# A change to a kernel

A Trainium2 kernel in raw Bass. Each change is traced through the code before it is run; then its result is given, and at the end why.

## The inputs

From the reference program:

~~~python
D_MODEL = 1024
BATCH = 1
SEQ = 512
DEPTH = 1
CHUNK = 64
QBLK = 128
A_QBLK = CHUNK
HEAD_DIM = 64
A_HEADS = 8
A_DIM = A_HEADS * HEAD_DIM
IDX_HEADS = 8
IDX_DIM = 64
TOPK_MAX = 256
B_HEADS = 8
B_DIM = B_HEADS * HEAD_DIM
C_HEADS = 4
C_HEAD_DIM = 128
C_DIM = C_HEADS * C_HEAD_DIM
N_MEM = 256
N_BRANCH = 3
D_FF = ((8 * D_MODEL // 3 + 255) // 256) * 256
REL_BUCKETS = 32
REL_MAX_DIST = 128
EPS = 1e-6
SPLIT_SIZES = (A_DIM, A_DIM, A_DIM, IDX_HEADS * IDX_DIM, IDX_DIM, IDX_HEADS,
               B_DIM, B_DIM, B_DIM, C_DIM, N_BRANCH * D_MODEL)
N_IN = sum(SPLIT_SIZES)
DEPTH_2 = 2
N_A = DEPTH_2 // 2
N_B = DEPTH_2 - N_A
PLE_DIM = 256
ROPE_THETA = 10000.0
A_HEADS_2 = 4
A_DQK = 128
A_DV = 256
A_QK = A_HEADS_2 * A_DQK
A_VW = A_HEADS_2 * A_DV
A_CONV = 4
A_CHUNK = 64
A_COLS = 2 * A_QK + 3 * A_VW + 2 * A_HEADS_2
B_KV_HEADS = 4
B_HD = 128
DILATED_GROUPS = ((128, 1), (512, 4), (2048, 16))
B_GROUPS = len(DILATED_GROUPS)
B_QW = B_GROUPS * B_KV_HEADS * B_HD
def setup_inputs(seed=0):
    out = dict(first_inputs(seed))
    for name, value in second_inputs(seed + 1).items():
        if name != "x":
            out[name + "_2"] = value
    return out
def setup_inputs(seed=0):
    import zlib
    import numpy as np
    out = dict(_drawn_inputs(seed))
    spreads = {}
    factors = {'b_gate': 8.0,
     'g_mem': 8.0,
     'g_mix_post': 3.319,
     'g_ffn_pre': 3.147,
     'g_ffn_post': 4.719,
     'hnorm_a_2': 3.598,
     'norm_kv_2': 8.0,
     'knorm_2': 8.0,
     'norm_b_2': 8.0,
     'qnorm_b_2': 8.0,
     'ple_norm_2': 7.307}
    for name, (base, spread) in spreads.items():
        noise = np.random.default_rng([zlib.crc32(name.encode()), seed]).standard_normal(out[name].shape)
        drawn = base * np.exp(spread * noise) if base else spread * noise
        out[name] = __import__('jax').numpy.asarray(drawn.astype(out[name].dtype))
    for name, factor in factors.items():
        out[name] = (out[name] * factor).astype(out[name].dtype)
    return out
~~~

## The kernel

This version passes the check below. Parts that the changes do not touch are left out, as marked.

~~~python
from contextlib import ExitStack
import math
import numpy as np
import concourse.bass as bass
from concourse import mybir
F32 = mybir.dt.float32
F32R = mybir.dt.float32r
ALU = mybir.AluOpType
ACT = mybir.ActivationFunctionType
AX_X = mybir.AxisListType.X
ds = bass.ds
P = 128
S = 512
# ... lines 14 to 74 left out
ROW_AT = [0, 128, 384, 768]
def constants():
    p, f = np.arange(P)[:, None], np.arange(P)[None, :]
    sq = np.zeros((P, len(SQ), P), np.float32)
    sq[:, SQ["ident"]] = p == f
    sq[:, SQ["ntri"]] = -1.0 * (p >= f)
    sq[:, SQ["nones"]] = -1.0
    sq[:, SQ["bmask"]] = p < f
    sq[:, SQ["mmask"]] = np.where(p <= f, 0.0, NEG)
    sq[:, SQ["adm"]] = np.where((p < 64) & (f >= 64), FILL, 0.0)
    rel = (np.arange(SPAN) - 511).astype(np.int32)
    n = np.abs(rel)
    ratio = np.log(np.maximum(n, 1).astype(np.float32) / np.float32(8)) / np.float32(math.log(16)) * np.float32(8)
    large = np.minimum(8 + ratio.astype(np.float32).astype(np.int32), 15)
    bucket = np.where(rel > 0, 16, 0) + np.where(n < 8, n, large)
    onehot = (np.arange(BUCKETS)[:, None] == bucket[None, ::-1]).astype(np.float32)
    inv = np.float32(10000.0) ** (-np.arange(0, 128, 2, dtype=np.float32) / np.float32(128))
    ang = np.arange(S, dtype=np.float32)[:, None] * inv[None, :]
    rope = np.stack([np.cos(ang), np.sin(ang)], 1).astype(np.float32)
    q, k = p, np.arange(4 * P)[None, :] - 3 * P
    dil = np.zeros((P, 256 + 512 + 512), np.float32)
    dist = q - k
    dil[:, 0:256] = np.where((dist >= 0) & (dist <= 128), 0.0, NEG)[:, 256:]
    for i, r in ((0, 4), (1, 16)):
        dil[:, 256 + 512 * i:768 + 512 * i] = np.where((dist >= 0) & (dist % r == 0), 0.0, NEG)
    pick = np.zeros((4, 4, P), np.float32)
    for h in range(4):
        pick[h, h] = 1.0
    return {"c_sq": sq.reshape(P, -1), "c_onehot": onehot, "c_rope": rope, "c_dil": dil,
            "c_pick": pick.reshape(4, -1)}
def head_and_tile(n):
    return 2 * (n // 8) + n % 2, n % 8 // 2
N_VEC = 12
LAG_T, LAG_OUT = 3, 4
BESIDE_C = [("iq", 0, 0, 5), ("iq", 1, 5, 8), ("aqk", 0, 13, 7)]
BESIDE_A = [("bqk", s, 8 * s, 8) for s in range(4)]
SCORE_STEPS = [6, 7, 8, 9, 10, 11, 14, 15, 16, 17, 18, 19]
IK_W = 72
def in_step(beside, step):
    return [(stage, s, b, k) for stage, s, first, steps in beside for b in range(2) for k in range(KD)
            if first + (KD * b + k) * steps // (2 * KD) == step]
def slabs_begun(beside, step):
    return [p[:2] for p in in_step(beside, step - 1) if p[2:] == (0, 0)]
def slabs_finished(beside, step):
    return [p[:2] for p in in_step(beside, step - 1) if p[2:] == (1, KD - 1)]
def score_pairs(step):
    return [(j, j // 3, 1 + j % 3) for j, at_step in enumerate(SCORE_STEPS) if at_step == step]
def score_bank(j):
    return 2 if j < 6 else 0
def word_of(u):
    return 4 * (u % 4)
def at(base, i, o, unroll=2):
    return base + o + unroll * i, (base + o) % 2, (base + o) // 2 + unroll // 2 * i
def over_slabs(eng, stage, body, first=0, count=None, unroll=2):
    n = COUNT[stage] - first if count is None else count
    full = n // unroll if n > unroll else 0
    if full:
        with eng.Fori(0, full) as i:
            for s in range(unroll):
                body(i, first + s, first + s + unroll * i)
    for s in range(full * unroll, n):
        body(0, first + s, first + s)
def build(nc, A):
    ctx = ExitStack()
    with ctx:
        _program(nc, A, ctx)
def _program(nc, A, ctx):
    SB0 = 16512
    ARENA = 115
    def place(name, kib, words, dtype=F32, parts=P):
        return nc.alloc_sbuf_tensor_at(name, [parts, words], dtype, offset=SB0 + int(kib * 1024))
    def arena(name, kib, words, dtype=F32, parts=P):
        return place(name, ARENA + kib, words, dtype, parts)
    def sem(name):
        return ctx.enter_context(nc.semaphore(name))
    resid = place("resid", 0, NT * D)
    R3 = resid[:].rearrange("p (t d) -> p t d", t=NT)
    raw = place("raw", 16, 2 * SLAB)
    w_hi = place("w_hi", 32, 2 * SLAB, F32R)
    w_lo = place("w_lo", 48, 2 * SLAB, F32R)
# ... lines 155 to 161 stand in the diff
    col = place("col", 112.5, V_ROWS)
    SMALL = [113.0]
    def small(name, words):
        t = place(name, SMALL[0], words)
        SMALL[0] += -(-words * 4 // 32) * 32 / 1024
        assert SMALL[0] <= ARENA
        return t
    NN = len(NORMS)
    sumsq = small("sumsq", NN * NT * 4)
    meansq = small("meansq", NN * NT)
    rstd = small("rstd", NN * NT)
    half_neg = small("half_neg", 16)
    iw = small("iw", NT * 8)
    negmax = small("negmax", 16)
    total = small("total", 16)
    inverse = small("inverse", 16)
    gate_bias = small("gate_bias", 2)
    a_col = small("a_col", 16)
    em_col = small("em_col", 16)
    den = small("den", 16)
    den_inv = small("den_inv", 16)
    head_ss = small("head_ss", 16)
    head_ms = small("head_ms", 16)
    head_rs = small("head_rs", 16)
    top8 = small("top8", 24)
    def const(name):
        return sq[:, SQ[name] * P:(SQ[name] + 1) * P]
    ROW = NT * D
    junk = arena("junk", 88, D)
    xs = arena("xs", 0, ROW)
    xs_mem = arena("xs_mem", 40, 2 * D)
    mem_rows = arena("mem_rows", 32, 2 * D)
    vec_rows = arena("vec_rows", 48, P)
    memT_hi = arena("memT_hi", 72, KD * N_MEM, F32R)
    memT_lo = arena("memT_lo", 80, KD * N_MEM, F32R)
    cqT = arena("cqT", 0, 4 * S)
    yc_hi, yc_lo = arena("yc_hi", 0, 4 * S, F32R), arena("yc_lo", 8, 4 * S, F32R)
    mkT, mv = arena("mkT", 64, 4 * N_MEM), arena("mv", 68, 2 * HALF)
    iqT, ikT = arena("iqT", 16, 4 * S), arena("ikT", 24, S)
    relu = arena("relu", 74, 4 * S)
    iw_row = arena("iw_row", 26, S, parts=8)
    masks, work = arena("masks", 48, PACK), arena("work", 53, PACK)
    bqkT = arena("bqkT", 16, 8 * S)
    yb_hi, yb_lo = arena("yb_hi", 16, 4 * S, F32R), arena("yb_lo", 24, 4 * S, F32R)
    bv = arena("bv", 64, NT * HALF)
    stick_a = [arena(f"stick_a{n}", k, PACK) for n, k in enumerate((72, 82, 48, 53))]
    sp_raw, sp_hi, sp_lo = arena("sp_raw", 77, PACK), arena("sp_hi", 87, PACK, F32R), arena("sp_lo", 58, PACK, F32R)
    sums_r = place("sums_r", 103.5, 2 * P, F32R)
    aqkT = arena("aqkT", 32, 8 * S)
    ya_hi, ya_lo = arena("ya_hi", 32, 4 * S, F32R), arena("ya_lo", 40, 4 * S, F32R)
    av = arena("av", 58, NT * HALF)
    onehot = arena("onehot", 54, SPAN, parts=BUCKETS)
    rel_sb = arena("rel_sb", 57, 8, parts=BUCKETS)
    bias_row = arena("bias_row", 60, SPAN, parts=8)
    bias = arena("bias", 66, 8 * S)
    offset = [arena(f"offset{a}", 53 + 2 * a, S) for a in range(2)]
    prob = [arena(f"prob{a}", 82 + 2 * a, S) for a in range(4)]
    probT = [place(f"probT{a}", 99.5 + 2 * a, S) for a in range(2)]
    merged_hi, merged_lo = arena("merged_hi", 48, KD * S, F32R), arena("merged_lo", 64, KD * S, F32R)
    gate = [arena(f"gate{a}", 80 + 2 * a, S) for a in range(2)]
    term, summed = arena("term", 84, S), arena("summed", 86, S)
    rows_out = arena("rows_out", 0, ROW)
    f_hi, f_lo = arena("f_hi", 0, NF * S, F32R), arena("f_lo", 44, NF * S, F32R)
    ff_sig, ff_prod = arena("ff_sig", 88, S), arena("ff_prod", 90, S)
    y_hi, y_lo = [ya_hi, yb_hi, yc_hi], [ya_lo, yb_lo, yc_lo]
    qk2T = arena("qk2T", 0, KD * S)
    V1W = 257
    v1 = arena("v1", 16, NT * 4 * V1W)
    o2, z2 = arena("o2", 33, ROW), arena("z2", 49, ROW)
    conv = [arena(f"conv{a}", 65 + 2 * a, S) for a in range(2)]
    convsig = [arena(f"convsig{a}", 69 + 2 * a, S) for a in range(2)]
    decay = [arena("decay0", 65, PACK), place("decay1", 80, PACK)]
    wts = [arena("wts0", 70, PACK), place("wts1", 85, PACK)]
    rows4 = [arena(n, 75 + 2 * i, S, parts=4) for i, n in enumerate(["i_row", "f_row", "nf_row", "a_row", "m_row", "em_row"])]
    i_row, f_row, nf_row, a_row, m_row, em_row = rows4
    y2_hi, y2_lo = arena("y2_hi", 0, KD * S, F32R), arena("y2_lo", 65, KD * S, F32R)
    ple_proj, ple_gate = arena("ple_proj", 33, ROW), arena("ple_gate", 49, ROW)
    p_rows = place("p_rows", 64, NT * 256)
    pT_hi, pT_lo = place("pT_hi", 68, 2 * S, F32R), place("pT_lo", 72, 2 * S, F32R)
    hk_hi, hk_lo = arena("hk_hi", 0, KD * S, F32R), arena("hk_lo", 16, KD * S, F32R)
# ... lines 242 to 252 left out
    prob3T = [place(f"prob3T{a}", 80 + 2 * a, S) for a in range(2)]
    prob_y = place("prob_y", 84, S)
    y3_hi, y3_lo = place("y3_hi", 64, 4 * S, F32R), place("y3_lo", 72, 4 * S, F32R)
    banks = ctx.enter_context(nc.psum_tensor("banks", [P, 8, 512], F32))
# ... lines 257 to 305 left out
    def diagonals(buf):
        return [buf[:, 0:1024].rearrange("p (t c) -> p t c", t=2)[:, :, 0:P],
                buf[:, TILE_AT[3]:TILE_AT[3] + 2 * P].rearrange("p (t c) -> p t c", t=2)]
# ... lines 309 to 404 left out
    def _(pool):
# ... lines 406 to 441 left out
        def keep_causal(buf, done, strict):
            for part in diagonals(buf):
# ... lines 444 to 517 left out
        for step in range(16):
# ... lines 519 to 521 left out
            buf = prob3[u % 4]
            pool.wait_ge(at_exp, u + 1)
            pool.tensor_tensor(buf[:, S:S + n], buf[:, S:S + n], buf[:, S + n:S + 2 * n], ALU.add).then_inc(w_sum, 1)
            pool.wait_ge(w_sum, 2 * step + 1)
            pool.tensor_tensor(buf[:, S + n - n0:S + n], buf[:, S + n - n0:S + n], buf[:, S - n0:S], ALU.add).then_inc(w_sum, 1)
# ... lines 527 to 530 left out
    def _(pe):
# ... lines 532 to 568 left out
        def rows_of(buf):
            return lambda t: buf[:, t * D:(t + 1) * D]
# ... lines 571 to 1037 left out
    def _(act):
# ... lines 1039 to 1119 left out
        def exponents(u, buf, n):
            act.wait_ge(at_neg, u + 1)
            act.activation(buf[:, 0:n], buf[:, 0:n], ACT.Exp, bias=negmax[:, word_of(u):word_of(u) + 1], scale=-1.0,
# ... lines 1123 to 1194 left out
        act.dma_start(bias[:].rearrange("p (h j) -> p h j", h=8), bass.AP(scratch, 1, [[1, P], [SPAN, 8], [1, S]])).then_inc(ld_bias, 16)
# ... lines 1196 to 1249 left out
        act.dma_start(dil[:], A["c_dil"]).then_inc(ld_late, 16)
# ... lines 1251 to 1441 left out
        for step in range(16 + LAG_OUT):
# ... lines 1443 to 1445 left out
            if step < 16:
                u = U_D + step
                n = (step % 4 + 1) * P
                buf = prob3[u % 4]
                b = word_of(u)
                packed = buf[:, S - min(n, 256):S + 2 * n]
# ... lines 1452 to 1457 left out
    def _(dve):
# ... lines 1459 to 1510 left out
        def normalise(u, buf, n):
# ... lines 1512 to 1514 left out
            dve.tensor_scalar(buf[:, 0:n], buf[:, 0:n], inverse[:, b:b + 1], None, ALU.mult).then_inc(at_norm, 1)
# ... lines 1516 to 1818 left out
            for t in range(NT):
                wait_tile(dve, plain_stage, t)
                ins = dve.tensor_copy(ple_proj[:, t * D + 512:(t + 1) * D], banks[:, 2 * t + 1, :])
            ins.then_inc(ev_v, 1)
            transposed_lo(g_name, KD, V_GAIN[g_name], h_hi, h_lo)
            dve.wait_ge(ev_v, EV_V[plain_stage] + 1)
            gates, proj = (b[:].rearrange("p (t d) -> p t d", t=NT) for b in (ple_gate, ple_proj))
            for j in range(2 * NT):
                t, c = j % NT, slice(512 * (j // NT), 512 * (j // NT) + 512)
                if j == NT and gate_stage == "pg0":
                    transposed_lo("kv3", 4, V_GAIN["kv3"], hk_hi, hk_lo)
                dve.wait_ge(ev_a, EV_A[gate_stage] + j + 1)
                link(dve.tensor_tensor(gates[:, t, c], gates[:, t, c], proj[:, t, c], ALU.mult))
                dve.tensor_tensor(R3[:, t, c], R3[:, t, c], gates[:, t, c], ALU.add).then_inc(r_cols, 1)
        gated_addition("wout2", "g0", "pg0", "pp0")
        dve.wait_ge(r_cols, 8)
        kv_root = mean_squares("kv3")
        transposed_lo("kv3", KD, V_GAIN["kv3"], hk_hi, hk_lo, first=4)
        scaled_rows("kv3", kv_root, resid, xs_b)
        def rope_tables(gain):
            cos_sin = rope[:].rearrange("p (t s c) -> p t s c", t=NT, s=2)
            gains = gain_row[:, gain:gain + P].rearrange("p (s c) -> p s c", s=2)
            gc, gs = (b[:].rearrange("p (t s c) -> p t s c", t=NT, s=2) for b in (rope_gc, rope_gs))
            for half in range(2):
                cos, sin = cos_sin[:, :, 0, :], cos_sin[:, :, 1, :]
                own, other = (gains[:, s, :].unsqueeze(1).broadcast_to([P, NT, 64]) for s in (half, 1 - half))
                dve.tensor_tensor(gc[:, :, half, :], cos, own, ALU.mult)
                ins = dve.scalar_tensor_tensor(out=gs[:, :, half, :], in0=sin, scalar=1.0 if half else -1.0, in1=other,
                                               op0=ALU.mult, op1=ALU.mult)
            link(ins)
        def rope_rows(group):
            dst = k3 if group == 0 else q3[group - 1]
            half = 0 if group == 0 else (group + 1) % 2
            for t in range(NT):
                bank, turned = banks[:, 4 * half + t, :], rope_u[t % 2]
                x = bank.rearrange("p (h c) -> p h c", h=4)
                u = turned[:].rearrange("p (h c) -> p h c", h=4)
                gc = rope_gc[:, t * P:(t + 1) * P].unsqueeze(1).broadcast_to([P, 4, P])
                gs = [rope_gs[:, t * P + 64 * k:t * P + 64 * k + 64].unsqueeze(1).broadcast_to([P, 4, 64]) for k in range(2)]
                dve.wait_ge(rp_sq, 4 * group + t + 1)
                dve.tensor_tensor(u[:, :, 0:64], x[:, :, 64:128], gs[0], ALU.mult)
                link(dve.tensor_tensor(u[:, :, 64:128], x[:, :, 0:64], gs[1], ALU.mult))
                link(dve.tensor_tensor(x, x, gc, ALU.mult))
                dve.tensor_tensor(dst[:, t * HALF:(t + 1) * HALF], bank, turned[:], ALU.add).then_inc(ev_v, 1)
                ins = dve.tensor_reduce(head_ss[:, 4 * t:4 * t + 4], rope_sq[:, t * HALF:(t + 1) * HALF].rearrange("p (h c) -> p h c", h=4),
                                        AX_X, ALU.add)
            link(ins)
            dve.tensor_scalar(head_ms[:, 0:16], head_ss[:, 0:16], 1.0 / P, EPS, ALU.mult, ALU.add).then_inc(rp_ms, 1)
        dve.wait_ge(ld_gain, 64)
        dve.wait_ge(ld_late, 48)
        rope_tables(0)
        rope_rows(0)
        dve.wait_ge(ev_v, EV_V["kv3"] + 4)
        rope_tables(P)
        transposed_lo("b3", KD, V_GAIN["b3"], h_hi, h_lo)
        for t in (1, 3):
            wait_tile(dve, "kv3", t, 1)
            dve.tensor_scalar(v3[:, t * HALF:(t + 1) * HALF], banks[:, 4 + t, :], root_of("kv3", t), None, ALU.mult).then_inc(ev_v, 1)
        rope_rows(1)
        rope_rows(2)
        transposed_lo("p1", 2, None, pT2_hi, pT2_lo)
        rope_rows(3)
        for s in range(COUNT["z3"]):
            dve.wait_ge(ev_a, EV_A["z3"] + s + 1)
            part = z3T[:, 2 * s * S:2 * (s + 1) * S]
            dve.tensor_tensor(part, flat[:, 2048 + 1024 * s:3072 + 1024 * s], part, ALU.mult).then_inc(ev_v, 1)
        dve.wait_ge(rp_Tc, 16)
        for step in range(16 + LAG_OUT):
            if step < 16:
                u, t = U_D + step, step % 4
                n = (t + 1) * P
                n0 = min(n, 256)
                b = word_of(u)
                dve.wait_ge(at_log, u + 1)
                dve.wait_ge(at_tr, u - 3)
                buf, b0 = prob3[u % 4], 3 * (u % 2)
                if t == 3:
                    parts = [(buf[:, 256:256 + 1280], flat[:, b0 * 512 + 256:b0 * 512 + 1536], dil[:])]
                elif t == 2:
                    parts = [(buf[:, S - 256:S], banks[:, b0, 0:256], dil[:, 0:256]),
# ... lines 1899 to 1906 stand in the diff
                                                   accum_out=negmax[:, b + i:b + i + 1])
                    if i < len(parts) - 1:
                        link(ins)
                ins.then_inc(at_neg, 1)
            if 2 <= step <= 17:
                u, t = U_D + step - 2, (step - 2) % 4
                n = (t + 1) * P
                b, buf = word_of(u), prob3[u % 4]
                dve.wait_ge(at_exp, u + 1)
                link(dve.reciprocal(inverse[:, b:b + 1], total[:, b:b + 1]))
                dve.wait_ge(w_sum, 2 * (step - 1))
                dve.tensor_scalar(buf[:, S:S + n], buf[:, S:S + n], inverse[:, b:b + 1], None, ALU.mult).then_inc(at_norm, 1)
            if (step - LAG_OUT) % 4 == 3 and step >= LAG_OUT:
                h = (step - LAG_OUT) // 4
                y, hi, lo = prob_y[:], y3_hi[:, h * S:(h + 1) * S], y3_lo[:, h * S:(h + 1) * S]
                dve.wait_ge(at_out, U_D + 4 * h + 4)
                dve.tensor_tensor(y, banks[:, 7, :], z3T[:, h * S:(h + 1) * S], ALU.mult).then_inc(at_y, 1)
                dve.wait_ge(at_y, h + 1)
                link(dve.tensor_copy(hi, y))
                dve.tensor_tensor(lo, y, hi.bitcast(F32), ALU.subtract).then_inc(at_lo, 1)
        gated_addition("wout3", "g1", "pg1", "pp1")
_INS = ["x", "mem", "rel_bias", "g_mix_pre", "w_in", "b_gate", "g_mem", "w_mem_kv", "w_up_a", "w_up_b", "w_up_c", "w_out",
        "g_mix_post", "g_ffn_pre", "w_ffn_in", "w_ffn_out", "g_ffn_post", "p_2", "norm_a_2", "w_in_a_2", "conv_a_2",
        "b_gate_a_2", "hnorm_a_2", "w_out_a_2", "norm_kv_2", "w_kv_2", "knorm_2", "norm_b_2", "w_in_b_2", "qnorm_b_2",
        "w_out_b_2", "ple_norm_2", "w_ple_gate_2", "w_ple_2"]
_FLAT = {"x": 1, "mem": 1, "g_mix_pre": 1, "w_in": 1, "b_gate": 1, "g_mem": 1, "w_mem_kv": 1, "w_up_a": 1, "w_up_b": 1, "w_up_c": 1,
         "w_out": 1, "g_mix_post": 1, "g_ffn_pre": 1, "w_ffn_in": 1, "w_ffn_out": 1, "g_ffn_post": 1, "norm_a_2": 1,
         "w_in_a_2": 1, "conv_a_2": 1, "b_gate_a_2": 1, "hnorm_a_2": 1, "w_out_a_2": 1, "norm_b_2": 1, "w_in_b_2": 1,
         "qnorm_b_2": 1, "w_out_b_2": 1}
def kernel(**inputs):
    import numpy as _np
    import concourse.bacc as _bacc
    from concourse import mybir as _mybir
    from concourse.bass_utils import run_bass_kernel_spmd as _run
    nc = _bacc.Bacc("TRN2", target_bir_lowering=False, num_devices=1)
    arrays, aps = {}, {}
    laid_out = {}
    for name in _INS:
        a = _np.asarray(inputs[name])
        a = a.reshape(a.shape[1:]) if name in _FLAT else a
        if name == "p_2":
            a = a.reshape(a.shape[0], a.shape[2], a.shape[3])
        laid_out[name] = _np.ascontiguousarray(a)
    laid_out.update(constants())
    for name, a in laid_out.items():
        arrays[f"in_{name}"] = a
        aps[name] = nc.dram_tensor(f"in_{name}", a.shape, _mybir.dt.from_np(a.dtype), kind="ExternalInput").ap()
    out = nc.dram_tensor("out", (1, S, D), _mybir.dt.float32, kind="ExternalOutput").ap()
    aps["out"] = out[0]
    build(nc, aps)
    r = _run(nc, [arrays], core_ids=[0])
    return r.results[0]["out"]
~~~

## The check

Each version is built for the chip and then run in the instruction-level simulator with its race detector on. The run must end, and the outputs must be finite and agree with the reference within bounds. A version can fail by a data race, a semaphore race, a deadlock, NaN or inf, wrong values, a read of memory that it has not written, or a refusal by the build. The simulator fills memory that was never written with NaN and refuses most reads of bytes that still belong to an earlier tile.

## Change 1, to the kernel above

~~~diff
--- before.py
+++ after.py
@@ -155,7 +155,7 @@
     h_hi = place("h_hi", 64, KD * S, F32R)
     h_lo = place("h_lo", 80, KD * S, F32R)
     sq = place("sq", 96, len(SQ) * P)
-    dil = place("dil", 99.5, 1280)
+    dil, dil_by_bank = place("dil", 99.5, 1280), place("dil_by_bank", 99.5, 1536)
     rope = place("rope", 104.5, NT * 128)
     pick = place("pick", 106.5, 4 * P)
     gain_row = place("gain_row", 108.5, D)
@@ -1899,8 +1899,8 @@
                              (buf[:, S:S + 2 * n].rearrange("p (w c) -> p w c", w=2), banks[:, b0 + 1:b0 + 3, 0:n],
                               dil[:, 256:].rearrange("p (w c) -> p w c", w=2)[:, :, S - n:S])]
                 else:
-                    masks_3 = bass.AP(dil, 256 - n, [[1280, P], [512, 3], [1, n]])
-                    parts = [(buf[:, S - n:S + 2 * n].rearrange("p (w c) -> p w c", w=3), banks[:, b0:b0 + 3, 0:n], masks_3)]
+                    parts = [(buf[:, S - n:S + 2 * n].rearrange("p (w c) -> p w c", w=3), banks[:, b0:b0 + 3, 0:n],
+                              dil_by_bank[:].rearrange("p (w c) -> p w c", w=3)[:, :, 256 - n:256])]
                 for i, (packed, logits, mask) in enumerate(parts):
                     ins = dve.tensor_tensor_reduce(out=packed, in0=logits, in1=mask, scale=-scale_c,
                                                    scalar=3.0e38 if i == 0 else negmax[:, b:b + 1], op0=ALU.add, op1=ALU.min,
~~~

### Trace

1. The diff, hunk by hunk.
 - Hunk 1 keeps `dil = place("dil", 99.5, 1280)` and adds `dil_by_bank` at 99.5 KiB with 1536 fp32 words per partition. Both sit at the same base.
 - Hunk 2 touches the `else` branch (t = 0 and 1) of the group D score reduction on `dve`. The mask operand `bass.AP(dil, 256 - n, [[1280, P], [512, 3], [1, n]])` becomes a rearranged slice of `dil_by_bank`. `packed`, `banks[:, b0:b0 + 3, 0:n]` and all semaphores stay.

2. Placement. `dil` takes 1280 × 4 = 5120 bytes, 99.5 to 104.5 KiB. `dil_by_bank` takes 6144 bytes, 99.5 to 105.5 KiB. `rope` starts at 104.5 KiB and takes 4 × 128 × 4 = 2048 bytes, to 106.5 KiB. The new name therefore covers words 1280 to 1535, which are the first 256 words of `rope`. Does the placement itself break something? `place` calls `alloc_sbuf_tensor_at` with an explicit offset, and overlapping names are already made that way: `probT0` at 99.5 and 101.5 KiB's `probT1` lie over `dil`, and `sums_r` at 103.5 KiB lies over its tail. No allocation after it moves, since each offset is a literal, and `SMALL` still starts at 113.0. The end at 105.5 KiB plus the 16512-byte base is far inside SBUF. The name `dil_by_bank` is new. The placement closes.

3. Elements read, t = 0. n = 128. Old pattern: start 128, windows at 128, 640, 1152, each 128 long, so words 128–255, 640–767, 1152–1279. New pattern: `"p (w c) -> p w c", w=3` gives c = 1536 / 3 = 512, and `256 - n:256` is 128:256. Windows are 128–255, 512 + 128 = 640–767, 1024 + 128 = 1152–1279. They are equal.

4. Elements read, t = 1. n = 256. Old: 0–255, 512–767, 1024–1279. New: slice 0:256, giving 0–255, 512–767, 1024–1279. Equal again. The last word is 1279, the last of `dil`, so no `rope` word is read and no extra range needs ordering. The branch is reached at steps 0, 1, 4, 5, 8, 9, 12, 13, with the same values of n each time.

5. Are these the right masks? `constants` fills `dil[:, 0:256]` from columns 256 onwards of a 512-wide mask, `256:768` for r = 4 and `768:1280` for r = 16. Window 0 ends at 256, window 1 at 768, window 2 at 1280, so each takes the last n columns of its mask. This matches `S - n:S` in the t = 2 branch.

6. Partition step. The old pattern stepped 1280 on a tensor whose row is 1280. The new view steps the row of `dil_by_bank`, 1536, on a tensor declared `[128, 1536]`. The Trainium skill's SBUF page requires dim 0 to step exactly one row of the tensor and applies later dims inside the partition. A step of one row is one partition in both cases, and the window step 512 with count 3 stays within 1536. Reading 1280-word data through a 1536-word name does not skew rows, because each partition's bytes begin at 99.5 KiB under either name.

7. Operand rules. Shapes: `packed` is `buf[:, S - n:S + 2 * n]`, 3n words as `[P, 3, n]`; logits are `[P, 3, n]`; the mask is `[P, 3, n]`. The dtype is F32, with offsets of 4-byte multiples. The only PSUM tensor input is the logits; the mask is in SBUF, so the limit of one PSUM tensor input on VectorE holds. All start at partition 0.

8. Who writes the bytes, under another name? `act.dma_start(dil[:], A["c_dil"]).then_inc(ld_late, 16)` writes words 0 to 1279 of every partition. `dve` executes `dve.wait_ge(ld_late, 48)` before `rope_tables(0)`, well ahead of the score loop. The t = 2 and t = 3 branches read the same bytes as `dil` under that same wait. Could the alias count as unwritten? It resolves to the same physical addresses, and those hold the DMA's data. The producers of the other `ld_late` increments are left out, but the wait and its value are unchanged.

9. Later overwrites. Could an access to `rope` or the `probT` buffers newly collide? The footprint is unchanged byte for byte, so no new pair of accesses exists. The `rope` reads in `rope_tables` precede the loop on the same engine and do not intersect words 0 to 1279 anyway.

10. Neighbours. No instruction is added or removed. `len(parts)` stays 1 for t < 2, and `ins.then_inc(at_neg, 1)` still fires once per step, as before.

11. Weighing. The riskiest item is the 1 KiB overhang of `dil_by_bank` into `rope`; it closes on `[:, :, 256 - n:256]`, whose last word is 1279. The remaining doubt is only a bookkeeping check on overlapping names, and the kernel already overlays this area. The forecast is that identical bytes are read in identical order and the version passes.

Verdict before the run: it passes the check (chance of passing: 95 in 100).

### Result

The version read memory that it had not written, or went out of bounds.

~~~text
RuntimeError: Attempt to read data for sbuf tensor dil_by_bank_57 (id: 14) accessed memory that's potentially conflicting with
  - dil_56 (line 145, 
~~~

## Trying a fix

The message refuses a read through `dil_by_bank_57` (id 14), because its memory potentially conflicts with `dil_56`. Line 145, given for `dil_56`, is the `return nc.alloc_sbuf_tensor_at(...)` of `place`; the message is cut after that number. Hunk 1 made a second tensor at 99.5. The only printed load of the masks, `act.dma_start(dil[:], A["c_dil"])`, writes through `dil`, so the bytes still belong to `dil` when the `else` branch reads them under the new name. Equal addresses do not transfer them. The repair can read through `dil` itself. Cut in five windows of 256 words, `dil` has the masks' ends in windows 0, 2 and 4. Loading through the wide name instead would break the t = 2 and t = 3 reads and keep the overhang into `rope`.

~~~diff
--- before.py
+++ after.py
@@ -156,5 +156,6 @@
     h_lo = place("h_lo", 80, KD * S, F32R)
     sq = place("sq", 96, len(SQ) * P)
-    dil, dil_by_bank = place("dil", 99.5, 1280), place("dil_by_bank", 99.5, 1536)
+    dil = place("dil", 99.5, 1280)
+    dil_by_bank = dil[:].rearrange("p (w c) -> p w c", w=5)[:, 0:5:2, :]
     rope = place("rope", 104.5, NT * 128)
     pick = place("pick", 106.5, 4 * P)
@@ -1901,5 +1902,5 @@
                 else:
                     parts = [(buf[:, S - n:S + 2 * n].rearrange("p (w c) -> p w c", w=3), banks[:, b0:b0 + 3, 0:n],
-                              dil_by_bank[:].rearrange("p (w c) -> p w c", w=3)[:, :, 256 - n:256])]
+                              dil_by_bank[:, :, 256 - n:256])]
                 for i, (packed, logits, mask) in enumerate(parts):
                     ins = dve.tensor_tensor_reduce(out=packed, in0=logits, in1=mask, scale=-scale_c,
~~~

The view belongs to `dil`, so reader and writer share one tensor. Windows 0, 2 and 4 start at words 0, 512 and 1024; the slice `256 - n:256` ends them at 256, 768 and 1280, as the original pattern did, with row step 1280 and shape `[P, 3, n]`. Nothing is allocated and no count moves. The new risk is the stepped slice `0:5:2`, a form no printed line uses, which must give three windows. That risk is small. Chance of passing: 90 in 100.

The patched version passed the check.

The run confirms that `0:5:2` gives three usable windows and that reading through `dil` satisfies the check; it was not run on a chip. The patch only quiets the check: the mask is read from the same words of each partition as in change 1, now through the tensor that owns them. It gives up the 1536-word name and the `w=3` cut, and keeps the rearranged view. On "a form no printed line uses": `bucket[None, ::-1]` is a stepped slice, but of a NumPy array.

## Why change 1 failed

The rule that decides the case comes from the message and the stated check: in most reads, this one among them, bytes must be read through the tensor that owns them, and an equal address is not enough. Before the change, `bass.AP(dil, 256 - n, ...)` named `dil`, the tensor that the load writes.

Only the checker objects. The SBUF page describes an operand as a start address plus steps and counts. Both names start at the same address in each partition, the words read end at 1279, and `dve.wait_ge(ld_late, 48)` is unchanged. A chip would read the same values (not run).

The trace in hindsight. Step 8 went wrong. It asked "Could the alias count as unwritten?" and answered "It resolves to the same physical addresses, and those hold the DMA's data". That settles the chip's view and assumes the simulator shares it. The check as printed refuses most reads of "bytes that still belong to an earlier tile", so the question should have stayed open and led to the failure.

Step 2 took `probT0`, `probT1` and `sums_r` over `dil` as precedent. They show that overlapping placement builds. They do not show one name reading what another wrote. Step 9, "no new pair of accesses exists", holds for bytes but not for names. Step 11 set the matter aside as "only a bookkeeping check" and ranked the overhang into `rope` as the riskiest item, though no read through the new name reaches it.

The window arithmetic in steps 3 and 4 and the partition step in step 6 recount correctly.

To carry over. When a change adds a second `alloc_sbuf_tensor_at` name over live data, check that every byte read through that name was last written through it; where bytes still belong to the other tensor, this simulator refuses most reads even if the addresses and values are the same.
